# A change to a kernel

A Trainium2 kernel in raw Bass. Each change is traced through the code before it is run; then its result is given, and at the end why.

## The inputs

From the reference program:

~~~python
D_MODEL = 1024
BATCH = 1
SEQ = 256
DEPTH = 2
DEC_BATCH = 8
DEC_SEQ = 16
PAST_LEN = 512
CHUNK = 64
QBLK = 128
N_MIXERS = 2
N_MLA = (DEPTH + 1) // 2
N_RET = DEPTH // 2
MLA_HEADS = D_MODEL // 128
QK_NOPE = 128
QK_ROPE = 64
V_HEAD = 128
Q_LORA = 3 * D_MODEL // 8
KV_LORA = D_MODEL // 4
MLA_SCALE = (QK_NOPE + QK_ROPE) ** -0.5
RET_HEADS = 4
RET_DK = D_MODEL // RET_HEADS
RET_DV = 2 * D_MODEL // RET_HEADS
FFN_DIM = 256 * ((8 * D_MODEL // 3 + 255) // 256)
EPS = 1e-6
ROPE_THETA = 10000.0
kernel_name = 'mla_retention_macaron_stream_step'
_drawn_inputs = setup_inputs
def setup_inputs(seed: int = 0) -> dict:
    key = jax.random.key(seed)
    ks = iter(jax.random.split(key, 40))
    D, F = D_MODEL, FFN_DIM
    def nrm(shape, scale=1.0):
        return jax.random.normal(next(ks), shape, jnp.float32) * scale
    def gain(shape):
        return 1.0 + 0.01 * jax.random.normal(next(ks), shape, jnp.float32)
    return {
        'x_prompt': nrm((BATCH, SEQ, D)),
        'x_sample': nrm((DEC_BATCH, DEC_SEQ, D)),
        'cache_ckv': nrm((N_MLA, DEC_BATCH, PAST_LEN, KV_LORA)),
        'cache_kpe': nrm((N_MLA, DEC_BATCH, PAST_LEN, QK_ROPE)),
        'state_ret': nrm((N_RET, DEC_BATCH, RET_HEADS, RET_DK, RET_DV)),
        'norm_ffn1': gain((DEPTH, D)),
        'w_ffn1_gate': nrm((DEPTH, D, F), D ** -0.5),
        'w_ffn1_up': nrm((DEPTH, D, F), D ** -0.5),
        'w_ffn1_down': nrm((DEPTH, F, D), F ** -0.5),
        'norm_mix': gain((DEPTH, D)),
        'w_dq': nrm((N_MLA, D, Q_LORA), D ** -0.5),
        'q_norm': gain((N_MLA, Q_LORA)),
        'w_uq': nrm((N_MLA, Q_LORA, MLA_HEADS * (QK_NOPE + QK_ROPE)), Q_LORA ** -0.5),
        'w_dkv': nrm((N_MLA, D, KV_LORA + QK_ROPE), D ** -0.5),
        'kv_norm': gain((N_MLA, KV_LORA)),
        'w_uk': nrm((N_MLA, KV_LORA, MLA_HEADS, QK_NOPE), KV_LORA ** -0.5),
        'w_uv': nrm((N_MLA, KV_LORA, MLA_HEADS, V_HEAD), KV_LORA ** -0.5),
        'w_o_mla': nrm((N_MLA, MLA_HEADS * V_HEAD, D), (MLA_HEADS * V_HEAD) ** -0.5),
        'w_ret_in': nrm((N_RET, D, 2 * RET_HEADS * RET_DK + 2 * RET_HEADS * RET_DV), D ** -0.5),
        'ret_gn': gain((N_RET, RET_HEADS * RET_DV)),
        'w_ret_out': nrm((N_RET, RET_HEADS * RET_DV, D), (RET_HEADS * RET_DV) ** -0.5),
        'norm_ffn2': gain((DEPTH, D)),
        'w_ffn2_gate': nrm((DEPTH, D, F), D ** -0.5),
        'w_ffn2_up': nrm((DEPTH, D, F), D ** -0.5),
        'w_ffn2_down': nrm((DEPTH, F, D), F ** -0.5),
        'norm_final': gain((D,)),
    }
def setup_inputs(seed=0):
    import zlib
    import numpy as np
    out = dict(_drawn_inputs(seed))
    spreads = {}
    factors = {'norm_ffn1': 6.905,
     'norm_mix': 3.635,
     'q_norm': 8.0,
     'kv_norm': 5.83,
     'ret_gn': 64.0,
     'norm_ffn2': 21.911,
     'norm_final': 31.365}
    for name, (base, spread) in spreads.items():
        noise = np.random.default_rng([zlib.crc32(name.encode()), seed]).standard_normal(out[name].shape)
        drawn = base * np.exp(spread * noise) if base else spread * noise
        out[name] = jnp.asarray(drawn.astype(out[name].dtype))
    for name, factor in factors.items():
        out[name] = (out[name] * factor).astype(out[name].dtype)
    return out
~~~

## The kernel

This version passes the check below. Parts that the changes do not touch are left out, as marked.

~~~python
import math
from contextlib import ExitStack
import concourse.bass as bass
import numpy as np
from concourse import mybir
from concourse.alu_op_type import AluOpType as ALU
F32 = mybir.dt.float32
F32R = mybir.dt.float32r
ACT = mybir.ActivationFunctionType
AX = mybir.AxisListType
P = 128
D_MODEL, SEQ, DEPTH, DEC_BATCH, DEC_SEQ, PAST_LEN = 1024, 256, 2, 8, 16, 512
CHUNK, QBLK = 64, 128
MLA_HEADS, NOPE, ROPE, Q_LORA, KV_LORA = D_MODEL // 128, 128, 64, 3 * D_MODEL // 8, D_MODEL // 4
MLA_SCALE = (NOPE + ROPE) ** -0.5
RET_HEADS = 4
RET_DK, RET_DV = D_MODEL // RET_HEADS, 2 * D_MODEL // RET_HEADS
FFN_DIM = 256 * ((8 * D_MODEL // 3 + 255) // 256)
EPS = 1e-6
ROPE_THETA = 10000.0
T = SEQ + DEC_BATCH * DEC_SEQ
TT = T // P
KD = D_MODEL // P
KF = FFN_DIM // P
KQ = Q_LORA // P
KV = KV_LORA // P
# ... lines 27 to 33 left out
KV_GAIN = Q_GAIN + KQ
RET_GAIN = KV_GAIN + KV
NG = RET_GAIN + RET_HEADS * RET_DV // P
N_NORMS = 3 * DEPTH + 1
STORES = 3 * TT
def stream_kernel(nc, a, out):
    ctx = ExitStack()
    with ctx:
        def sb(name, shape, dt=F32, where=ctx):
            return where.enter_context(nc.sbuf_tensor(name, shape, dt))
# ... lines 44 to 49 left out
        def sem(name):
            if name not in sems:
                sems[name] = ctx.enter_context(nc.semaphore(name))
            return sems[name]
        X = sb("X", [P, KD, T])
        XH = sb("XH", [P, KD, T], F32R)
        XL = sb("XL", [P, KD, T], F32R)
        RAW = sb("RAW", [P, 2, SLOT])
        WH = sb("WH", [P, 2, SLOT], F32R)
        WL = sb("WL", [P, 2, SLOT], F32R)
        gains = sb("gains", [P, NG])
        ident = sb("ident", [P, P])
        ones = sb("ones", [P, P])
        rsb = sb("rsb", [P, T + TT])
# ... lines 64 to 67 left out
        bank = [ctx.enter_context(nc.psum_tensor(f"bank{i}", [P, 512], F32)) for i in range(8)]
        gate_ps, up_ps, down_ps, norm_ps, misc_ps = bank[0:2], bank[2:4], bank[4:6], bank[6], bank[7]
# ... lines 70 to 72 left out
            gs = sb("gs", [P, 2, T], F32, r)
# ... lines 74 to 82 left out
        hi_done, lo_done, multiplied = sem("hi_done"), sem("lo_done"), sem("multiplied")
# ... lines 84 to 108 left out
        def product(pe, ps, w, k, xh, xl, first, last):
            wh, wl = w(WH, k), w(WL, k)
            pe.matmul(ps, wh, xh, start=first, stop=False)
            pe.matmul(ps, wh, xl, start=False, stop=False)
            return pe.matmul(ps, wl, xh, start=False, stop=last)
# ... lines 114 to 196 left out
                self.gate_done, self.scaled = sem("gate_done"), sem("gate_scaled")
# ... lines 198 to 200 left out
            def slot(self, c):
                return c % 2
# ... lines 203 to 356 left out
                sp.dma_start(dst, ytok[:, t, :]).then_inc(sem("stored"), 16)
# ... lines 358 to 404 left out
        class Mla:
# ... lines 406 to 409 left out
            def look_act(self, act, q):
                c = self.c0 + q + 2
                if self.widths[q + 2]:
                    split_hi(act, c, c % 2, c // 2, self.widths[q + 2])
            def look_dve(self, dve, q):
                if self.widths[q + 2]:
                    split_lo(dve, self.c0 + q + 2, (self.c0 + q) % 2, self.widths[q + 2])
# ... lines 417 to 450 left out
                                sp.dma_start(dst, tok[:, t, lo:hi]).then_inc(sem("stored"), 16)
# ... lines 452 to 584 left out
                def turn(h):
                    pe.wait_ge(sem("m_pr"), 2 * (h + 1))
                    if h < 2:
                        pe.wait_ge(sem("m_tok"), TT)
                    if h >= 2:
                        pe.wait_ge(sem("m_prT"), h - 1)
                    for i in range(SC // P):
                        mm = pe.transpose(down_ps[h % 2][:, i * P:(i + 1) * P], pr[:, h % 2, i * P:(i + 1) * P], ident[:, :])
                    mm.then_inc(sem("m_prTurned"), 1)
# ... lines 594 to 655 left out
                def turn(b):
                    pe.wait_ge(sem("m_ps"), b + 1)
                    if b == 0:
                        pe.wait_ge(sem("m_ol"), MLA_HEADS)
                    if b >= 1:
                        pe.wait_ge(sem("m_psT"), 2 * b)
                    for k in range(NC + 1):
                        ps = down_ps[1][:, k * P:(k + 1) * P] if k < NC else norm_ps[:, 0:P]
                        mm = pe.transpose(ps, ps_[:, b % 2, k * P:(k + 1) * P], ident[:, :])
                    mm.then_inc(sem("m_psTurned"), 1)
# ... lines 666 to 692 left out
            def act(self, act):
# ... lines 694 to 714 left out
                for i in range(MLA_HEADS + 3):
# ... lines 716 to 725 left out
                    if 0 <= h < MLA_HEADS:
# ... lines 727 to 730 left out
                        for blk in range(NP):
                            n = (blk + 1) * QBLK
                            act.activation(pr[:, h % 2, at:at + n], up_ps[h % 2][:, at:at + n], ACT.Exp,
                                           bias=stat[:, h % 2, 2 + blk:3 + blk], scale=MLA_SCALE,
                                           accum_out=stat[:, h % 2, 4 + blk:5 + blk]).then_inc(sem("m_exp"), 1)
# ... lines 736 to 748 left out
                for i in range(DEC_BATCH + 3):
# ... lines 750 to 757 left out
                    if 0 <= b < DEC_BATCH:
                        act.wait_ge(sem("m_snegmax"), b + 1)
                        act.wait_ge(sem("m_zero"), b + 1)
                        act.activation(ps_[:, b % 2, PAST], up_ps[1][:, :], ACT.Exp, bias=stat[:, b % 2, 2:3], scale=MLA_SCALE,
                                       accum_out=stat[:, b % 2, 4:5]).then_inc(sem("m_sexp"), 1)
                        at = PAST_LEN + b * DEC_SEQ
                        act.activation(ps_[:, b % 2, at:at + DEC_SEQ], down_ps[0][:, 0:DEC_SEQ], ACT.Exp,
                                       bias=stat[:, b % 2, 2:3], scale=MLA_SCALE,
                                       accum_out=stat[:, b % 2, 5:6]).then_inc(sem("m_sexp"), 1)
# ... lines 767 to 779 left out
                act.wait_ge(sem("stored"), 16 * 2 * TT)
# ... lines 781 to 784 left out
            def dve(self, dve):
                c0 = self.c0
# ... lines 787 to 819 left out
                for g in range(4):
                    q = 3 + g
                    for part in range(3):
                        dve.wait_ge(*((multiplied, c0 + q + 1) if part == 2 else (sem("m_part0"), 3 + 2 * g + part + 1)))
                        dst = qn[:, 2 * g + part, :] if part < 2 else pe_raw[:, :]
# ... lines 825 to 834 left out
                for i in range(MLA_HEADS + 3):
# ... lines 836 to 841 left out
                    if 0 <= h < MLA_HEADS:
                        dve.wait_ge(sem("m_scores"), h + 1)
                        at = 0
# ... lines 845 to 855 left out
                        at = 0
# ... lines 857 to 861 left out
                for i in range(DEC_BATCH + 3):
                    b = i
                    if b < DEC_BATCH:
# ... lines 865 to 867 left out
                        dve.tensor_copy(kt[0:ROPE, b % 2, KV, :], up_ps[0][0:ROPE, :]).then_inc(sem("m_kt_dve"), 1)
# ... lines 869 to 875 left out
                    if 0 <= b < DEC_BATCH:
                        st = stat[:, b % 2, :]
                        dve.wait_ge(sem("m_sscores"), b + 1)
                        dve.tensor_reduce(st[:, 0:1], up_ps[1][:, :], AX.X, ALU.max).then_inc(sem("m_smax"), 1)
                        dve.tensor_reduce(st[:, 1:2], down_ps[0][:, 0:DEC_SEQ], AX.X, ALU.max).then_inc(sem("m_smax"), 1)
                        dve.wait_ge(sem("m_smax"), 3 * b + 2)
                        dve.tensor_tensor(st[:, 3:4], st[:, 0:1], st[:, 1:2], ALU.max).then_inc(sem("m_smax"), 1)
                        dve.wait_ge(sem("m_smax"), 3 * b + 3)
                        dve.tensor_scalar(st[:, 2:3], st[:, 3:4], -MLA_SCALE, None, ALU.mult).then_inc(sem("m_snegmax"), 1)
                        dve.wait_ge(sem("m_sexp"), 2 * (b + 1))
                        dve.tensor_tensor(st[:, 6:7], st[:, 4:5], st[:, 5:6], ALU.add).then_inc(sem("m_sinv"), 1)
                        dve.wait_ge(sem("m_sinv"), 2 * b + 1)
                        dve.reciprocal(st[:, 7:8], st[:, 6:7]).then_inc(sem("m_sinv"), 1)
                        dve.wait_ge(sem("m_sinv"), 2 * b + 2)
                        dve.tensor_scalar(ps_[:, b % 2, :], ps_[:, b % 2, :], st[:, 7:8], None, ALU.mult).then_inc(sem("m_ps"), 1)
                for i in range(2):
                    dve.wait_ge(sem("m_oh"), MLA_HEADS + i + 1)
                    dve.tensor_tensor(XL[:, 4 * i:4 * i + 4, SEQ:T], down_ps[i][:, :].rearrange("p (h n) -> p h n", h=4),
                                      XH[:, 4 * i:4 * i + 4, SEQ:T].bitcast(F32), ALU.subtract).then_inc(sem("m_ol"), 1)
                for g in range(KD // 2):
                    for part in range(2):
                        m = 2 * g + part
                        dve.wait_ge(*((multiplied, c0 + 7 + g + 1) if part else (sem("m_o_part0"), g + 1)))
# ... lines 899 to 901 left out
                dve.wait_ge(sem("stored"), 16 * 2 * TT)
# ... lines 903 to 905 left out
            def pool(self, pool):
                pool.wait_ge(multiplied, self.c0)
# ... lines 908 to 911 left out
                for name, src, n, total, ready in (("q", cq, KQ, acc_q, 0), ("kv", ckv, KV, acc_kv, KQ)):
                    for t in range(n):
# ... lines 914 to 916 left out
                        dst = sq[:, 0, :] if t else total[:, :]
                        pool.tensor_tensor(dst, src[:, t, :], src[:, t, :], ALU.mult)\
                            .then_inc(sem(f"m_sq_{name}" if t else f"m_acc_{name}"), 1)
                        if t:
                            pool.wait_ge(sem(f"m_sq_{name}"), t)
                            pool.tensor_tensor(total[:, :], total[:, :], sq[:, 0, :], ALU.add).then_inc(sem(f"m_acc_{name}"), 1)
                pool.wait_ge(sem("m_rope"), 3 + 3 * 4)
                pool.tensor_copy(qps[:, :, :, :], qp[:, :, SEQ:T].rearrange("p h (b q) -> p b h q", b=DEC_BATCH))\
                    .then_inc(sem("m_qps"), 1)
                for b in range(DEC_BATCH):
                    if b == 0:
                        pool.wait_ge(sem("m_prT"), MLA_HEADS)
                        pool.wait_ge(sem("m_ol"), MLA_HEADS)
                    if b >= 2:
                        pool.wait_ge(sem("m_psTurned"), b - 1)
# ... lines 932 to 938 stand in the diff
        with ExitStack() as r:
            rtab = sb("rtab", [P, 2, T], F32, r)
            rturn = sb("rturn", [P, 2, T], F32, r)
            hc = sb("hc", [P, HC], F32, r)
            rot4 = sb("rot4", [P, 4, T], F32, r)
            qT = sb("qT", [P, D, T], F32, r)
            kT = sb("kT", [P, D, T], F32, r)
            kz = sb("kz", [P, 4, RET_DK], F32, r)
            vt = sb("vt", [P, TT, HV], F32, r)
# ... lines 948 to 956 stand in the diff
            zf = sb("zf", [P, 2, T], F32, r)
            zh = sb("zh", [P, E, T], F32R, r)
# ... lines 959 to 969 stand in the diff
            def look_dve(self, dve, h, q):
                split_lo(dve, self.c0 + q + 2 + self.PER * h, (self.c0 + q) % 2, SLOT)
            def sp(self, sp):
                win = a["w_ret_in"][0].rearrange("(k p) n -> p k n", p=P)
                wout = a["w_ret_out"][0].rearrange("(k p) n -> p k n", p=P)
                first, second = (0, KD * P), (KD * P, 2 * KD * P)
                k0, v0 = RET_HEADS * RET_DK, 2 * RET_HEADS * RET_DK
                g0 = v0 + RET_HEADS * HV
                def chunk(h, q, pieces):
# ... lines 979 to 997 stand in the diff
                    for j in range(2):
                        chunk(h, 4 + j, tiles(h * HV + (g0 + j * 2 * P)))
# ... lines 1000 to 1021 stand in the diff
            def pe(self, pe):
                pe.wait_ge(sem("xl"), KD * (self.s + 1))
                norm_sum_pe(pe, self.s)
                with pe.Fori(0, RET_HEADS) as h:
                    self.pe_head(pe, h)
            def pe_head(self, pe, h):
                c = self.c0 + self.PER * h
                def slot(q):
                    return (self.c0 + q) % 2
                def columns(q, banks, free=None):
                    pe.wait_ge(lo_done, c + (q + 1))
                    if free:
                        pe.wait_ge(*free)
                    for part, ps in enumerate(banks):
                        for k in range(KD):
                            mm = product(pe, ps[:, 0:T], lambda W, k: W[:, slot(q), (part * KD + k) * P:(part * KD + k + 1) * P],
                                         k, XH[:, k, :], XL[:, k, :], k == 0, k == KD - 1)
                        mm.then_inc(multiplied if part else sem("r_part"), 1)
                def values(q, banks, free=None):
                    pe.wait_ge(lo_done, c + (q + 1))
                    if free:
                        pe.wait_ge(*free)
                    for t, ps in enumerate(banks):
                        for k in range(KD):
                            wh, wl = WH[:, slot(q), k * 2 * P:(k + 1) * 2 * P], WL[:, slot(q), k * 2 * P:(k + 1) * 2 * P]
                            xh, xl = XH[:, k, t * P:(t + 1) * P], XL[:, k, t * P:(t + 1) * P]
                            pe.matmul(ps[:, 0:2 * P], xh, wh, start=(k == 0), stop=False)
# ... lines 1049 to 1125 stand in the diff
                for m in range(KD):
                    norm_tile_act(act, self.s + 1, m, gain(KD * (self.s + 1) + m), self.x_base)
                norm_root_act(act, self.s + 1)
            def act_head(self, act, h):
# ... lines 1130 to 1170 stand in the diff
                    dve.wait_ge(self.stored[i], 16)
                    ins = dve.tensor_tensor(rturn[:, i, :], rtab[:, i, :], rsb[:, 0:T], ALU.mult)
                    ins.then_inc(sem("r_rturn"), 1)
                dve.wait_ge(sem("r_rturn"), 2)
                dve.tensor_copy(rst[:, 2, 3:4], ones[:, 0:1]).then_inc(self.x_done, 1)
                with dve.Fori(0, RET_HEADS) as h:
                    self.dve_head(dve, h)
                for m in range(KD):
                    norm_tile_dve(dve, self.s + 1, m, gain(KD * (self.s + 1) + m))
                norm_root_dve(dve, self.s + 1)
            def dve_head(self, dve, h):
                c = self.c0 + self.PER * h
                cos, sin = rturn[:, 0, :], rturn[:, 1, :]
                for i in range(2):
# ... lines 1185 to 1260 stand in the diff
                        pool.tensor_tensor(dst[:, 1, :], rot4[:, 1, :], rot4[:, 3, :], ALU.add).then_inc(sem("r_T"), 1)
                        if i == 0:
# ... lines 1263 to 1272 stand in the diff
        c_last = c_ret + Retention.PER * RET_HEADS
        whole, half = (SLOT, SLOT), (0, 0)
        phases = [Ffn(0, 0, 1, 0, 0, whole), Mla(1, c_mla, whole), Ffn(1, 0, 2, 2, c_mla + Mla.N_CHUNKS, whole),
                  Ffn(2, 1, 1, 3, c_mla + Mla.N_CHUNKS + C, whole), Retention(4, c_ret), Ffn(3, 1, 2, 5, c_last, half)]
        block = ctx.enter_context(nc.Block())
        @block.sync
# ... lines 1279 to 1286 stand in the diff
                if isinstance(ph, Retention):
                    ph.sp_end(sp)
            sp.wait_ge(sem("stored"), 16 * STORES)
        @block.gpsimd
        def _(pool):
            start_pool(pool)
            norm_sums_pool(pool, 0)
            for ph in phases:
# ... lines 1295 to 1313 left out
def constants():
# ... lines 1315 to 1320 left out
    turn, half = np.zeros((P, P), f), ROPE // 2
# ... lines 1322 to 1325 left out
    cos, sin = angles(ROPE)
    mla = np.concatenate([turn, np.tile(cos, (4, 1)), np.tile(sin, (4, 1))], axis=1)
    lg = np.log(f(1.0) - f(2.0) ** (-5.0 - np.arange(RET_HEADS, dtype=f))).astype(f).astype(np.float64)
    scale = RET_DK ** -0.5
# ... lines 1330 to 1364 left out
~~~

## The check

Each version is built for the chip and then run in the instruction-level simulator with its race detector on. The run must end, and the outputs must be finite and agree with the reference within bounds. A version can fail by a data race, a semaphore race, a deadlock, NaN or inf, wrong values, a read of memory that it has not written, or a refusal by the build. The simulator fills memory that was never written with NaN and refuses most reads of bytes that still belong to an earlier tile.

## Change 1, to the kernel above

~~~diff
--- before.py
+++ after.py
@@ -932,7 +932,9 @@
                     pool.memset(ps_[:, b % 2, NEW], 0.0).then_inc(sem("m_zero"), 1)
                 norm_sums_pool(pool, self.s + 1)
         HV, E, D = RET_DV, RET_DV // P, RET_DK // P
-        ST_SLOTS = 4
+        PAIR = 2 * DEC_SEQ
+        PAIRS = DEC_BATCH // 2
+        N_NEW = D * (DEC_BATCH + 1)
         HC = 4 * P + P + 8
         DECAY, XI, ZETA = slice(0, 4 * P), slice(4 * P, 5 * P), 5 * P
         G16 = ZETA + 4
@@ -948,9 +950,8 @@
             gt = sb("gt", [P, 2, T], F32, r)
             sg = sb("sg", [P, E, T], F32, r)
             at_ = sb("at_", [P, 4 * P], F32, r)
-            qz = sb("qz", [P, D, DEC_BATCH * (P + DEC_SEQ)], F32, r)
-            st = sb("st", [P, ST_SLOTS, D, HV], F32, r)
-            ns = sb("ns", [P, 2, D, HV], F32, r)
+            qz = sb("qz", [P, D, DEC_BATCH * PAIR], F32, r)
+            st = sb("st", [P, DEC_BATCH, D, HV], F32, r)
             nsp = sb("nsp", [P, D, HV], F32, r)
             on = sb("on", [P, TT, HV], F32, r)
             rst = sb("rst", [P, 3, 4], F32, r)
@@ -959,11 +960,20 @@
             zl = sb("zl", [P, E, T], F32R, r)
         class Retention:
             PER = 8
-            STORES = (16 * (DEC_BATCH // 2 + 1), 16 * (DEC_BATCH // 2))
+            STORES = (16 * PAIRS, 16 * (PAIRS + 1))
             def __init__(self, s, c0):
                 self.s, self.c0 = s, c0
                 self.stored = (sem("r_stored0"), sem("r_stored1"))
+                self.st_in = (sem("r_st_in0"), sem("r_st_in1"))
                 self.x_base = 1 + KD * (RET_HEADS - 1)
+            Q_BANKS, K_BANKS = (bank[1], bank[7]), (bank[2], bank[3])
+            V_BANKS = ((bank[0], bank[4], bank[5]), (bank[6], bank[1], bank[7]))
+            TURNED_K, SCORES = (bank[2], bank[2], bank[3]), bank[4]
+            O_BANKS = (bank[5], bank[6], bank[7])
+            G_BANKS = (bank[0], bank[1], bank[0], bank[1])
+            NEW_BANKS = (bank[2:6] * 3) + [bank[2], bank[3], bank[4], bank[6], bank[7], bank[1]]
+            TURNED_O = (bank[6], bank[7], bank[0], bank[5])
+            OUT_BANKS = (bank[0], bank[5], bank[2], bank[3], bank[4], bank[6], bank[0], bank[5])
             def look_act(self, act, h, q):
                 c, s = self.c0 + q + 2, (self.c0 + q) % 2
                 split_hi(act, c + self.PER * h, s, c // 2 + self.PER // 2 * h, SLOT)
@@ -979,19 +989,9 @@
                     load(sp, self.c0 + q + self.PER * h, (self.c0 + q) % 2, pieces)
                 def tiles(col):
                     return [(first, win[:, :, bass.ds(col, P)]), (second, win[:, :, bass.ds(col + P, P)])]
-                def head_of(x, h):
-                    return x.rearrange("h (d p) e -> p (h d) e", p=P)[:, bass.ds(h * D, D), :]
-                def state(src, b):
-                    sp.dma_start(st[:, b % ST_SLOTS, :, :], src).then_inc(sem(f"r_st_in{b % ST_SLOTS}"), 16)
                 with sp.Fori(0, RET_HEADS) as h:
                     chunk(h, 0, tiles(h * RET_DK))
                     chunk(h, 1, tiles(h * RET_DK + k0))
-                    tables = a["c_ret"][:, bass.ds(h * HC, HC)]
-                    old = [head_of(a["state_ret"][0, b], h) for b in range(DEC_BATCH)]
-                    sp.wait_ge(self.x_done, KD * h + 1)
-                    sp.dma_start(hc[:, :], tables).then_inc(sem("r_hc_in"), 16)
-                    for b in range(ST_SLOTS):
-                        state(old[b], b)
                     for j in range(2):
                         w = win[:, :, bass.ds(h * HV + (v0 + j * 2 * P), 2 * P)]
                         chunk(h, 2 + j, [(first, w[:, 0:KD // 2, :]), (second, w[:, KD // 2:KD, :])])
@@ -1000,22 +1000,9 @@
                     for j in range(2):
                         w = wout[:, :, j * 4 * P:(j + 1) * 4 * P]
                         chunk(h, 6 + j, [(first, w[:, bass.ds(h * E, E // 2), :]), (second, w[:, bass.ds(h * E + E // 2, E // 2), :])])
-                    dst = head_of(out["new_state_prompt"][0, 0], h)
-                    new = [head_of(out["new_state_sample"][0, b], h) for b in range(DEC_BATCH)]
-                    sp.wait_ge(sem("r_ns"), 18 * h + 2)
-                    sp.dma_start(dst, nsp[:, :, :]).then_inc(self.stored[0], 16)
-                    for b in range(DEC_BATCH):
-                        sp.wait_ge(sem("r_ns"), 18 * h + (2 + 2 * (b + 1)))
-                        sp.dma_start(new[b], ns[:, b % 2, :, :]).then_inc(self.stored[b % 2], 16)
-                        if b + ST_SLOTS < DEC_BATCH:
-                            state(old[b + ST_SLOTS], b + ST_SLOTS)
             @property
             def x_done(self):
                 return sem(f"x_ready{self.s + 1}")
-            def sp_start(self, sp):
-                sp.wait_ge(multiplied, self.c0)
-                for i in range(2):
-                    sp.dma_start(rtab[:, i, :], a["c_rtab"][:, i * T:(i + 1) * T]).then_inc(self.stored[i], 16)
             def sp_end(self, sp):
                 for i in range(2):
                     sp.wait_ge(self.stored[i], self.STORES[i] * RET_HEADS + 16)
@@ -1049,77 +1036,104 @@
                             pe.matmul(ps[:, 0:2 * P], xh, wl, start=False, stop=False)
                             mm = pe.matmul(ps[:, 0:2 * P], xl, wh, start=False, stop=(k == KD - 1))
                         mm.then_inc(multiplied if t == TT - 1 else sem("r_part"), 1)
+                columns(0, self.Q_BANKS)
                 pe.wait_ge(self.x_done, KD * h + 1)
-                columns(0, (gate_ps[0], up_ps[0]))
-                columns(1, (gate_ps[1], up_ps[1]))
-                values(2, (down_ps[0], down_ps[1], norm_ps))
-                values(3, (gate_ps[0], up_ps[0], misc_ps), (sem("r_rot"), 8 * h + 4))
-                columns(4, (gate_ps[1], up_ps[1]), (sem("r_rot"), 8 * h + 8))
-                columns(5, (down_ps[0], down_ps[1]), (sem("r_v"), 6 * h + 3))
+                columns(1, self.K_BANKS)
+                values(2, self.V_BANKS[0])
+                values(3, self.V_BANKS[1], (sem("r_rot"), 8 * h + 4))
                 pe.wait_ge(sem("r_T"), 4 * h + 4)
-                pe.wait_ge(sem("r_v"), 6 * h + 6)
-                for t in range(TT):
-                    ps = (norm_ps, norm_ps, misc_ps)[t]
+                for t, ps in enumerate(self.TURNED_K):
                     for d in range(D):
                         at = (t % 2 * D + d) * P
                         mm = pe.transpose(ps[:, at:at + P], kT[:, d, t * P:(t + 1) * P], ident[:, :])
                 mm.then_inc(sem("r_k_turned"), 1)
+                pe.wait_ge(sem("r_v"), 6 * h + 2)
                 for at, ks, qs in ((0, slice(0, P), slice(0, SEQ)), (2 * P, slice(P, SEQ), slice(P, SEQ)),
                                    (3 * P, slice(SEQ, T), slice(SEQ, T))):
                     n = qs.stop - qs.start
                     for d in range(D):
-                        mm = pe.matmul(gate_ps[0][:, at:at + n], kT[:, d, ks], qT[:, d, qs], start=(d == 0), stop=(d == D - 1))
+                        mm = pe.matmul(self.SCORES[:, at:at + n], kT[:, d, ks], qT[:, d, qs], start=(d == 0), stop=(d == D - 1))
                 mm.then_inc(sem("r_scores"), 1)
+                o0, o1, os = self.O_BANKS
+                pe.wait_ge(sem("r_v"), 6 * h + 6)
+                pe.wait_ge(sem("r_qz"), D * h + D)
+                for odd in range(2):
+                    pe.wait_ge(self.st_in[odd], 16 * PAIRS * h + 16 * PAIRS)
+                    for d in range(D):
+                        for j in range(PAIRS):
+                            b = 2 * j + odd
+                            pe.matmul(os[j * PAIR:(j + 1) * PAIR, :], qz[:, d, b * PAIR:(b + 1) * PAIR], st[:, b, d, :],
+                                      start=(odd == 0 and d == 0), stop=False)
                 pe.wait_ge(sem("r_at"), h + 1)
-                pe.matmul(up_ps[0][:, :], at_[:, 0:P], vt[:, 0, :], start=True, stop=True)
-                pe.wait_ge(sem("r_gt"), 4 * h + 4)
-                pe.matmul(gate_ps[1][:, :], at_[:, P:2 * P], vt[:, 0, :], start=True, stop=False)
-                pe.matmul(gate_ps[1][:, :], at_[:, 2 * P:3 * P], vt[:, 1, :], start=False, stop=True).then_inc(sem("r_o"), 1)
-                ring = (norm_ps, misc_ps, down_ps[0])
-                pe.wait_ge(sem("r_kz"), 4 * h + 4)
+                pe.matmul(os[:, :], at_[:, 3 * P:4 * P], vt[:, 2, :], start=False, stop=True)
+                pe.matmul(o0[:, :], at_[:, 0:P], vt[:, 0, :], start=True, stop=True)
+                pe.matmul(o1[:, :], at_[:, P:2 * P], vt[:, 0, :], start=True, stop=False)
+                pe.matmul(o1[:, :], at_[:, 2 * P:3 * P], vt[:, 1, :], start=False, stop=True).then_inc(sem("r_o"), 1)
+                def new_states(part):
+                    odd, d = part // D, part % D
+                    if part == 0:
+                        pe.wait_ge(sem("r_kz"), 4 * h + 4)
+                        pe.wait_ge(sem("r_on"), TT * h + 1)
+                    for j in range(PAIRS):
+                        n = PAIRS * part + j
+                        if part:
+                            pe.wait_ge(sem("r_ns"), N_NEW * h + (n - PAIRS + 1))
+                        if part == 3 and j == 3:
+                            pe.wait_ge(sem("r_z"), E * h + 1)
+                        rows = slice(j * PAIR, (j + 1) * PAIR)
+                        pe.matmul(self.NEW_BANKS[n][:, :], kz[rows, 2 + odd, d * P:(d + 1) * P], vt[rows, 2, :],
+                                  start=True, stop=True).then_inc(sem("r_new"), 1)
+                def gate(n):
+                    q, part = 4 + n // 2, n % 2
+                    if part == 0:
+                        pe.wait_ge(lo_done, c + (q + 1))
+                    if n >= 2:
+                        pe.wait_ge(sem("r_gt"), E * h + (n - 1))
+                    for k in range(KD):
+                        mm = product(pe, self.G_BANKS[n][:, 0:T], lambda W, k: W[:, slot(q), (part * KD + k) * P:(part * KD + k + 1) * P],
+                                     k, XH[:, k, :], XL[:, k, :], k == 0, k == KD - 1)
+                    mm.then_inc(multiplied if part else sem("r_part"), 1)
+                def turn(e):
+                    for t in range(TT):
+                        mm = pe.transpose(self.TURNED_O[e][:, t * P:(t + 1) * P], on[:, t, e * P:(e + 1) * P], ident[:, :])
+                    mm.then_inc(sem("r_o_turned"), 1)
+                for n in range(3):
+                    gate(n)
+                    new_states(n)
+                pe.wait_ge(sem("r_on"), TT * h + TT)
+                turn(0)
+                turn(1)
+                gate(3)
+                pe.wait_ge(sem("r_gt"), E * h + 3)
+                turn(2)
+                pe.wait_ge(sem("r_ns"), N_NEW * h + 3 * PAIRS)
+                turn(3)
+                new_states(3)
                 for d in range(D):
+                    if d == 0:
+                        pe.wait_ge(sem("r_z"), E * h + 2)
+                    else:
+                        pe.wait_ge(sem("r_gt"), E * h + E)
                     for t in range(2):
-                        mm = pe.matmul(ring[d][:, :], kz[:, t, d * P:(d + 1) * P], vt[:, t, :], start=(t == 0), stop=(t == 1))
+                        mm = pe.matmul(self.NEW_BANKS[4 * PAIRS + d][:, :], kz[:, t, d * P:(d + 1) * P], vt[:, t, :],
+                                       start=(t == 0), stop=(t == 1))
                     mm.then_inc(sem("r_new"), 1)
-                so = down_ps[1]
-                pe.matmul(so[:, :], at_[:, 3 * P:4 * P], vt[:, 2, :], start=True, stop=False)
-                pe.wait_ge(sem("r_qz"), 2 * h + 2)
-                for b in range(DEC_BATCH):
-                    pe.wait_ge(sem(f"r_st_in{b % ST_SLOTS}"), 16 * (DEC_BATCH // ST_SLOTS) * h + 16 * (b // ST_SLOTS + 1))
-                    for d in range(D):
-                        mm = pe.matmul(so[:, :], qz[:, d, b * P:(b + 1) * P], st[:, b % ST_SLOTS, d, :], start=False,
-                                       stop=(b == DEC_BATCH - 1 and d == D - 1))
-                    if b == DEC_BATCH - 1:
-                        mm.then_inc(sem("r_o"), 1)
-                    rows = slice(b // 2 * 2 * DEC_SEQ, (b // 2 + 1) * 2 * DEC_SEQ)
-                    for d in range(D):
-                        j = 2 + 2 * b + d
-                        if j >= 3:
-                            pe.wait_ge(sem("r_ns"), 18 * h + (j - 2))
-                        pe.matmul(ring[j % 3][:, :], kz[rows, 2 + b % 2, d * P:(d + 1) * P], vt[rows, 2, :],
-                                  start=True, stop=True).then_inc(sem("r_new"), 1)
-                    if b == DEC_BATCH // 2:
-                        self.pe_turn(pe, h, (0, 1))
-                self.pe_turn(pe, h, (2,))
-                for q in (6, 7):
-                    pe.wait_ge(lo_done, c + (q + 1))
-                    banks = (norm_ps, misc_ps, down_ps[0], down_ps[1]) if q == 6 else (gate_ps[0], up_ps[0], gate_ps[1], up_ps[1])
-                    if q == 6:
-                        pe.wait_ge(sem("r_ns"), 18 * h + 18)
-                    for m, ps in enumerate(banks):
-                        for k in range(E):
-                            if q == 6 and m == 0:
-                                pe.wait_ge(sem("r_zl"), E * h + (k + 1))
-                            mm = product(pe, ps[:, 0:T], lambda W, k: W[:, slot(q), (4 * k + m) * P:(4 * k + m + 1) * P],
-                                         k, zh[:, k, :], zl[:, k, :], k == 0, k == E - 1)
-                        mm.then_inc(multiplied if m == 3 else sem("r_out"), 1)
-            def pe_turn(self, pe, h, ts):
-                pe.wait_ge(sem("r_on"), 3 * h + (ts[-1] + 1))
-                for e, ps in enumerate((gate_ps[0], up_ps[0], gate_ps[1], up_ps[1])):
-                    for t in ts:
-                        mm = pe.transpose(ps[:, t * P:(t + 1) * P], on[:, t, e * P:(e + 1) * P], ident[:, :])
-                    if ts[-1] == TT - 1:
-                        mm.then_inc(sem("r_o_turned"), 1)
+                for m, ps in enumerate(self.OUT_BANKS):
+                    q = 6 + m // 4
+                    if m % 4 == 0:
+                        pe.wait_ge(lo_done, c + (q + 1))
+                    if m == 0:
+                        pe.wait_ge(sem("r_z"), E * h + 3)
+                    if m == 2:
+                        pe.wait_ge(sem("r_ns"), N_NEW * h + N_NEW)
+                    if m >= 6:
+                        pe.wait_ge(self.x_done, KD * h + (m - 6 + 2))
+                    for k in range(E):
+                        if m == 0:
+                            pe.wait_ge(sem("r_zl"), E * h + (k + 1))
+                        mm = product(pe, ps[:, 0:T], lambda W, k: W[:, slot(q), (4 * k + m % 4) * P:(4 * k + m % 4 + 1) * P],
+                                     k, zh[:, k, :], zl[:, k, :], k == 0, k == E - 1)
+                    mm.then_inc(multiplied if m % 4 == 3 else sem("r_out"), 1)
             def act(self, act):
                 with act.Fori(0, RET_HEADS) as h:
                     self.act_head(act, h)
@@ -1130,41 +1144,48 @@
                 c = self.c0 + self.PER * h
                 self.look_act(act, h, 0)
                 self.look_act(act, h, 1)
-                for j in range(2):
-                    for t, ps in enumerate((down_ps[0], down_ps[1], norm_ps) if j == 0 else (gate_ps[0], up_ps[0], misc_ps)):
+                def value_tiles(j):
+                    for t, ps in enumerate(self.V_BANKS[j]):
                         if t < TT - 1:
                             act.wait_ge(sem("r_part"), 8 * h + (2 + 2 * j + t + 1))
                         else:
                             act.wait_ge(multiplied, c + (2 + j + 1))
                         act.activation(vt[:, t, j * 2 * P:(j + 1) * 2 * P], ps[:, 0:2 * P], ACT.Copy,
                                        scale=rsb[:, T + t:T + t + 1]).then_inc(sem("r_v"), 1)
-                    self.look_act(act, h, 2 + j)
-                for e in range(E):
+                def silu(e):
                     act.wait_ge(sem("r_gt"), E * h + (e + 1))
                     act.activation(sg[:, e, :], gt[:, e % 2, :], ACT.Silu).then_inc(sem("r_sg"), 1)
-                    if e % 2:
-                        self.look_act(act, h, 4 + e // 2)
+                def z_hi(e):
+                    act.wait_ge(sem("r_z"), E * h + (e + 1))
+                    act.activation(zh[:, e, :], zf[:, e % 2, :], ACT.Copy).then_inc(sem("r_zh"), 1)
+                value_tiles(0)
+                self.look_act(act, h, 2)
+                value_tiles(1)
                 act.wait_ge(sem("r_hc_in"), 16 * h + 16)
                 act.wait_ge(sem("r_k_turned"), h + 1)
-                for i, src in enumerate((norm_ps[:, 0:RET_DK], norm_ps[:, RET_DK:2 * RET_DK], misc_ps[:, 0:RET_DK], misc_ps[:, 0:RET_DK])):
+                t0, t1, ts = (ps[:, at:at + RET_DK] for ps, at in zip(self.TURNED_K, (0, RET_DK, 0)))
+                for i, src in enumerate((t0, t1, ts, ts)):
                     act.activation(kz[:, i, :], src, ACT.Copy, scale=hc[:, ZETA + i:ZETA + i + 1]).then_inc(sem("r_kz"), 1)
-                def normalise(ts, o, v):
-                    banks = (up_ps[0], gate_ps[1], down_ps[1])
-                    act.wait_ge(sem("r_o"), 2 * h + o)
-                    for t in ts:
-                        act.activation(on[:, t, :], banks[t][:, :], ACT.Square, accum_out=rst[:, 0, t:t + 1]).then_inc(sem("r_sq"), 1)
-                    act.wait_ge(sem("r_var"), 4 * h + v)
-                    act.activation(rst[:, 2, ts[0]:ts[-1] + 1], rst[:, 1, ts[0]:ts[-1] + 1], ACT.Sqrt).then_inc(sem("r_root"), 1)
-                    act.wait_ge(sem("r_root"), 2 * h + o)
-                    for t in ts:
-                        act.activation(on[:, t, :], banks[t][:, :], ACT.Copy, scale=rst[:, 2, t:t + 1]).then_inc(sem("r_on"), 1)
-                normalise((0, 1), 1, 2)
-                normalise((2,), 2, 4)
-                for e in range(E):
-                    act.wait_ge(sem("r_z"), E * h + (e + 1))
-                    act.activation(zh[:, e, :], zf[:, e % 2, :], ACT.Copy).then_inc(sem("r_zh"), 1)
-                self.look_act(act, h, 6)
-                self.look_act(act, h, 7)
+                self.look_act(act, h, 3)
+                act.wait_ge(sem("r_o"), h + 1)
+                for t in range(TT):
+                    act.activation(on[:, t, :], self.O_BANKS[t][:, :], ACT.Square, accum_out=rst[:, 0, t:t + 1]).then_inc(sem("r_sq"), 1)
+                act.wait_ge(sem("r_var"), 2 * h + 2)
+                act.activation(rst[:, 2, 0:TT], rst[:, 1, 0:TT], ACT.Sqrt).then_inc(sem("r_root"), 1)
+                act.wait_ge(sem("r_root"), h + 1)
+                for t in range(TT):
+                    act.activation(on[:, t, :], self.O_BANKS[t][:, :], ACT.Copy, scale=rst[:, 2, t:t + 1]).then_inc(sem("r_on"), 1)
+                silu(0)
+                silu(1)
+                self.look_act(act, h, 4)
+                silu(2)
+                z_hi(0)
+                z_hi(1)
+                silu(3)
+                z_hi(2)
+                z_hi(3)
+                for q in (5, 6, 7):
+                    self.look_act(act, h, q)
             def dve(self, dve):
                 dve.wait_ge(sem("rs"), self.s + 1)
                 for i in range(2):
@@ -1185,76 +1206,92 @@
                     dve.wait_ge(sem("r_part"), 8 * h + (i + 1))
                     if i:
                         dve.wait_ge(sem("r_T"), 4 * h + 2)
-                    dve.tensor_tensor(rot4[:, 0, :], gate_ps[i][:, 0:T], cos, ALU.mult).then_inc(sem("r_rot"), 1)
-                    dve.tensor_tensor(rot4[:, 1, :], gate_ps[i][:, 0:T], sin, ALU.mult).then_inc(sem("r_rot"), 1)
+                    x1, x2 = (self.Q_BANKS, self.K_BANKS)[i]
+                    dve.tensor_tensor(rot4[:, 0, :], x1[:, 0:T], cos, ALU.mult).then_inc(sem("r_rot"), 1)
+                    dve.tensor_tensor(rot4[:, 1, :], x1[:, 0:T], sin, ALU.mult).then_inc(sem("r_rot"), 1)
                     dve.wait_ge(multiplied, c + (i + 1))
-                    dve.tensor_tensor(rot4[:, 2, :], up_ps[i][:, 0:T], sin, ALU.mult).then_inc(sem("r_rot"), 1)
-                    dve.tensor_tensor(rot4[:, 3, :], up_ps[i][:, 0:T], cos, ALU.mult).then_inc(sem("r_rot"), 1)
+                    dve.tensor_tensor(rot4[:, 2, :], x2[:, 0:T], sin, ALU.mult).then_inc(sem("r_rot"), 1)
+                    dve.tensor_tensor(rot4[:, 3, :], x2[:, 0:T], cos, ALU.mult).then_inc(sem("r_rot"), 1)
                     self.look_dve(dve, h, i)
                 self.look_dve(dve, h, 2)
+                dve.wait_ge(sem("r_hc_in"), 16 * h + 16)
+                dve.wait_ge(sem("r_scores"), h + 1)
+                dve.tensor_tensor(at_[:, :], self.SCORES[:, :], hc[:, DECAY], ALU.mult).then_inc(sem("r_at"), 1)
                 self.look_dve(dve, h, 3)
-                for e in range(E):
+                dve.wait_ge(sem("r_sq"), TT * h + TT)
+                dve.tensor_scalar(rst[:, 1, 0:TT], rst[:, 0, 0:TT], 1.0 / HV, EPS, ALU.mult, ALU.add).then_inc(sem("r_var"), 1)
+                dve.wait_ge(sem("r_var"), 2 * h + 1)
+                dve.reciprocal(rst[:, 1, 0:TT], rst[:, 1, 0:TT]).then_inc(sem("r_var"), 1)
+                def gate(e):
                     if e % 2:
                         dve.wait_ge(multiplied, c + (4 + e // 2 + 1))
                     else:
                         dve.wait_ge(sem("r_part"), 8 * h + (6 + e // 2 + 1))
                     if e >= 2:
                         dve.wait_ge(sem("r_sg"), E * h + (e - 1))
-                    ps = (gate_ps[1], up_ps[1], down_ps[0], down_ps[1])[e]
-                    dve.tensor_tensor(gt[:, e % 2, :], ps[:, 0:T], rsb[:, 0:T], ALU.mult).then_inc(sem("r_gt"), 1)
-                    if e % 2:
-                        self.look_dve(dve, h, 4 + e // 2)
-                dve.wait_ge(sem("r_hc_in"), 16 * h + 16)
-                dve.wait_ge(sem("r_scores"), h + 1)
-                dve.tensor_tensor(at_[:, :], gate_ps[0][:, :], hc[:, DECAY], ALU.mult).then_inc(sem("r_at"), 1)
-                def variance(t0, t1, v):
-                    dve.wait_ge(sem("r_sq"), 3 * h + t1)
-                    dve.tensor_scalar(rst[:, 1, t0:t1], rst[:, 0, t0:t1], 1.0 / HV, EPS, ALU.mult, ALU.add).then_inc(sem("r_var"), 1)
-                    dve.wait_ge(sem("r_var"), 4 * h + v)
-                    dve.reciprocal(rst[:, 1, t0:t1], rst[:, 1, t0:t1]).then_inc(sem("r_var"), 1)
-                variance(0, 2, 1)
-                ring = (norm_ps, misc_ps, down_ps[0])
-                for j in range(18):
-                    dve.wait_ge(sem("r_new"), 18 * h + (j + 1))
-                    if j < 2:
-                        if j == 0:
-                            dve.wait_ge(self.stored[0], self.STORES[0] * h + 16)
-                        dve.tensor_copy(nsp[:, j, :], ring[j][:, :]).then_inc(sem("r_ns"), 1)
-                        continue
-                    b, d = j // 2 - 1, j % 2
-                    if b >= 1 and d == 0:
-                        dve.wait_ge(self.stored[b % 2], self.STORES[b % 2] * h + 16 * (b // 2 + (2, 1)[b % 2]))
-                    dve.scalar_tensor_tensor(ns[:, b % 2, d, :], st[:, b % ST_SLOTS, d, :], hc[:, G16:G16 + 1], ring[j % 3][:, :],
-                                             ALU.mult, ALU.add).then_inc(sem("r_ns"), 1)
-                variance(2, 3, 3)
-                for e in range(E):
+                    dve.tensor_tensor(gt[:, e % 2, :], self.G_BANKS[e][:, 0:T], rsb[:, 0:T], ALU.mult).then_inc(sem("r_gt"), 1)
+                def new_states(part):
+                    odd, d = part // D, part % D
+                    for j in range(PAIRS):
+                        n = PAIRS * part + j
+                        dve.wait_ge(sem("r_new"), N_NEW * h + (n + 1))
+                        old = st[:, 2 * j + odd, d, :]
+                        dve.scalar_tensor_tensor(old, old, hc[:, G16:G16 + 1], self.NEW_BANKS[n][:, :],
+                                                 ALU.mult, ALU.add).then_inc(sem("r_ns"), 1)
+                def z(e):
                     dve.wait_ge(sem("r_o_turned"), E * h + (e + 1))
+                    dve.wait_ge(sem("r_sg"), E * h + (e + 1))
                     if e >= 2:
                         dve.wait_ge(sem("r_zl"), E * h + (e - 1))
-                    ps = (gate_ps[0], up_ps[0], gate_ps[1], up_ps[1])[e]
-                    dve.scalar_tensor_tensor(zf[:, e % 2, :], ps[:, 0:T], gains[:, bass.ds(E * h + (RET_GAIN + e), 1)], sg[:, e, :],
-                                             ALU.mult, ALU.mult).then_inc(sem("r_z"), 1)
-                    if e >= 1:
-                        self.dve_zl(dve, h, e - 1)
-                self.dve_zl(dve, h, E - 1)
-                for q in (6, 7):
-                    banks = (norm_ps, misc_ps, down_ps[0], down_ps[1]) if q == 6 else (gate_ps[0], up_ps[0], gate_ps[1], up_ps[1])
-                    for m, ps in enumerate(banks):
-                        if m < 3:
-                            dve.wait_ge(sem("r_out"), 6 * h + (3 * (q - 6) + m + 1))
-                        else:
-                            dve.wait_ge(multiplied, c + (q + 1))
-                        mm = 4 * (q - 6) + m
-                        dve.tensor_tensor(X[:, mm, :], X[:, mm, :], ps[:, 0:T], ALU.add).then_inc(self.x_done, 1)
-                    self.look_dve(dve, h, q)
+                    dve.scalar_tensor_tensor(zf[:, e % 2, :], self.TURNED_O[e][:, 0:T], gains[:, bass.ds(E * h + (RET_GAIN + e), 1)],
+                                             sg[:, e, :], ALU.mult, ALU.mult).then_inc(sem("r_z"), 1)
+                for e in range(2):
+                    gate(e)
+                    new_states(e)
+                self.look_dve(dve, h, 4)
+                gate(2)
+                new_states(2)
+                z(0)
+                z(1)
+                self.dve_zl(dve, h, 0)
+                self.dve_zl(dve, h, 1)
+                gate(3)
+                z(2)
+                z(3)
+                self.dve_zl(dve, h, 2)
+                self.dve_zl(dve, h, 3)
+                new_states(3)
+                dve.wait_ge(self.stored[1], self.STORES[1] * h + 16)
+                for d in range(D):
+                    n = 4 * PAIRS + d
+                    dve.wait_ge(sem("r_new"), N_NEW * h + (n + 1))
+                    dve.tensor_copy(nsp[:, d, :], self.NEW_BANKS[n][:, :]).then_inc(sem("r_ns"), 1)
+                self.look_dve(dve, h, 5)
+                for m, ps in enumerate(self.OUT_BANKS):
+                    if m % 4 < 3:
+                        dve.wait_ge(sem("r_out"), 6 * h + (3 * (m // 4) + m % 4 + 1))
+                    else:
+                        dve.wait_ge(multiplied, c + (6 + m // 4 + 1))
+                    dve.tensor_tensor(X[:, m, :], X[:, m, :], ps[:, 0:T], ALU.add).then_inc(self.x_done, 1)
+                    if m % 4 == 3:
+                        self.look_dve(dve, h, 6 + m // 4)
             def dve_zl(self, dve, h, e):
                 dve.wait_ge(sem("r_zh"), E * h + (e + 1))
                 dve.tensor_tensor(zl[:, e, :], zf[:, e % 2, :], zh[:, e, :].bitcast(F32), ALU.subtract).then_inc(sem("r_zl"), 1)
             def pool(self, pool):
                 pool.wait_ge(multiplied, self.c0)
+                for i in range(2):
+                    pool.dma_start(rtab[:, i, :], a["c_rtab"][:, i * T:(i + 1) * T]).then_inc(self.stored[i], 16)
                 pool.memset(qz[:, :, :], 0.0).then_inc(sem("r_zero"), 1)
                 pool.wait_ge(sem("r_zero"), 1)
+                def head_of(x, h):
+                    return x.rearrange("h (d p) e -> p (h d) e", p=P)[:, bass.ds(h * D, D), :]
                 with pool.Fori(0, RET_HEADS) as h:
+                    pool.dma_start(hc[:, :], a["c_ret"][:, bass.ds(h * HC, HC)]).then_inc(sem("r_hc_in"), 16)
+                    for odd in range(2):
+                        pool.wait_ge(self.stored[odd], self.STORES[odd] * h + 16)
+                        for b in range(odd, DEC_BATCH, 2):
+                            pool.dma_start(st[:, b, :, :], head_of(a["state_ret"][0, b], h)).then_inc(self.st_in[odd], 16)
                     for i, dst in enumerate((qT, kT)):
                         pool.wait_ge(sem("r_rot"), 8 * h + (4 * i + 4))
                         pool.tensor_tensor(dst[:, 0, :], rot4[:, 0, :], rot4[:, 2, :], ALU.subtract).then_inc(sem("r_T"), 1)
@@ -1263,10 +1300,17 @@
                             pool.wait_ge(sem("r_hc_in"), 16 * h + 16)
                             pool.wait_ge(sem("r_T"), 4 * h + 2)
                             for d in range(D):
-                                pool.tensor_tensor(qz[:, d, :].rearrange("p (b n) -> p b n", n=P + DEC_SEQ)[:, :, 0:DEC_SEQ],
-                                                   qT[:, d, SEQ:T].rearrange("p (b n) -> p b n", n=DEC_SEQ),
-                                                   hc[:, XI].rearrange("p (b n) -> p b n", n=DEC_SEQ), ALU.mult)\
-                                    .then_inc(sem("r_qz"), 1)
+                                def runs(x, n):
+                                    return x.rearrange("p (j e n) -> p j e n", e=n, n=DEC_SEQ)
+                                pool.tensor_tensor(runs(qz[:, d, :], 4)[:, :, 0:4:3, :], runs(qT[:, d, SEQ:T], 2),
+                                                   runs(hc[:, XI], 2), ALU.mult).then_inc(sem("r_qz"), 1)
+                    for odd in range(2):
+                        pool.wait_ge(sem("r_ns"), N_NEW * h + 2 * PAIRS * (odd + 1))
+                        for b in range(odd, DEC_BATCH, 2):
+                            pool.dma_start(head_of(out["new_state_sample"][0, b], h), st[:, b, :, :])\
+                                .then_inc(self.stored[odd], 16)
+                    pool.wait_ge(sem("r_ns"), N_NEW * h + N_NEW)
+                    pool.dma_start(head_of(out["new_state_prompt"][0, 0], h), nsp[:, :, :]).then_inc(self.stored[1], 16)
                 norm_sums_pool(pool, self.s + 1, self.x_base)
         C = 2 * KD + KF
         c_mla, c_ret = C, 3 * C + Mla.N_CHUNKS
@@ -1279,8 +1323,6 @@
         def _(sp):
             start_sp(sp)
             for ph in phases:
-                if isinstance(ph, Retention):
-                    ph.sp_start(sp)
                 ph.sp(sp)
             end_sp(sp)
             for ph in phases:
~~~

### Trace

**Step 1. Hunks in order.**
- Constants: `ST_SLOTS` goes; `PAIR`=32, `PAIRS`=4, `N_NEW`=18 arrive (D=2, E=4, TT=3).
- Buffers: `qz` shrinks to [P,2,256], `st` holds all 8 batches, `ns` goes.
- Class head: `STORES`=(64, 80), `st_in`, bank tables.
- `sp`: loses table, state and result DMAs, and `sp_start`.
- `pe_head`: `columns(0)` moves ahead of the `x_done` wait; new banks; quadrant outputs for `os`; new states interleaved with gates and transposes.
- `act_head`, `dve_head`: reordered; `st` updated in place.
- `pool`: issues `rtab`, `hc`, `st` loads and result stores; `qz` layout changes.

**Step 2. Space.** `qz` goes from 9216 to 2048 bytes, `st` from 16384 to 32768, and `ns` (8192) leaves, so growth is 1024 bytes. The printed Retention buffers now total about 103 KB and the printed global buffers about 89 KB if SLOT is 2048, well below the usable 208 KiB. The left-out globals are unseen.

**Step 3. Is the `qz` layout right?** `runs(qz[:, d, :], 4)[:, :, 0:4:3, :]` splits 256 columns into j=4, e=4, n=16 and takes e=0 and e=3. For j=0, batch 0 sits at columns 0..15 and batch 1 at 48..63. The matmul takes `b*PAIR:(b+1)*PAIR`: b=0 uses 0..31 (query in rows 0..15), b=1 uses 32..63 (query in rows 16..31). For j=3, b=7 uses 224..255 with data at 240..255. The other columns come from the memset, ordered by `r_zero`. The sources are [4,2,16], matching shape, with three free dimensions.

**Step 4. Do the `os` groups clear each other?** The first writes, odd=0, d=0, have `start=True`, one per 32-partition quadrant of bank 7. The Trainium skill's PSUM page says the zero region is the bank over the written quadrants only, so j=1 does not clear j=0. Later writes and the full `at_[:, 3 * P:4 * P]` matmul have `start=False` and accumulate. All use K=128, so no different row tiles meet in this bank. Outputs start at 0, 32, 64, 96, legal column positions on the TensorE page.

**Step 5. Early banks.**
- `columns(0)` writes banks 1 and 7 before `x_done`. For h≥1, bank 7 was n=16 and bank 1 n=17; PE waited `r_ns` for all 18 at m==2, and neither is in `OUT_BANKS`.
- For h=0, bank 1 was a gate bank of the previous FFN. Bank 7 would matter if `norm_sum_pe` used `misc_ps`; its body is left out.
- K banks 2, 3 and V banks 0, 4, 5 follow `x_done` ≥ 8h+1, so all output adds of the earlier head are done. V banks 6, 1, 7 follow `r_rot` 8h+4, which frees 1 and 7.
- Turned K in 2 and 3 follows `r_T` 4h+4, which needs all eight rotations. Scores in 4 follow `r_v` 6h+2. O banks 5, 6, 7 follow `r_v` 6h+6.

**Step 6. New-state banks.** n=0..3 use 2, 3, 4, 5: `r_kz` frees 2 and 3, `r_at` frees 4, `r_on` 3h+1 frees 5. n=4 waits for 1, so n=0 has left bank 2; n=12 waits for 9. n=15 uses bank 6 after `r_z` 1, the reader of `TURNED_O[0]`. n=16 uses 7 after `r_z` 2; n=17 uses 1 after `r_gt` 4. Turn 2 uses bank 0 after `r_gt` 3; turn 3 uses 5 after `r_ns` 12. Output m=0 uses 0 after `r_z` 3. Does m=1 in bank 5 lack a wait? The m=0 loop waits `r_zl` through 4, which implies z(3) read bank 5. m=6 and m=7 wait `x_done` 8h+2 and 8h+3, the adds of m=0 and m=1.

**Step 7. Deadlock, one head.** PE: gate 0, new 0, gate 1, new 1, gate 2, new 2, turns 0 and 1, gate 3, turns 2 and 3, new 3, prompt, outputs. DVE: gate 0, new 0, gate 1, new 1, look 4, gate 2, new 2, z0, z1, zl0, zl1, gate 3, z2, z3, zl2, zl3, new 3. ACT: silu 0, silu 1, look 4, silu 2, z_hi 0 and 1, silu 3, z_hi 2 and 3, looks 5 to 7.
- DVE look 4 needs ACT look 4, after silu 1, needing `r_gt` 2 from gate 1, already issued.
- zl0 needs z_hi(0), after silu 2 and gate 2, both earlier.
- gate 3 needs PE past turn 1, which needs new 2 consumed and `r_on`.
- z3 needs silu 3, after `r_gt` 4 and z_hi(1).
- Chunk 7 comes from look 5, before DVE's output adds; PE needs it only at m=4.
No cycle appears. `split_hi` and `split_lo` bodies are left out.

**Step 8. Counts.** `r_part`: 1+1+2+2+2=8. `multiplied`: 8 per head. `r_out`: 6. `r_qz`: 2. `r_var`: 2. `r_ns`: 16+2=18; stores wait for 8, 16 and 18, matching even, odd and prompt.

**Step 9. DMA semaphores.** `st_in[odd]` gets four 16s per head and PE waits for all 64(h+1). `stored[0]` has 16 for `rtab` plus 64 per head; `stored[1]` 16 plus 80. Could head h's odd stores meet DVE's `stored[1]` wait of 80h+16 instead of the earlier prompt store? Pool passes that same value before loading the odd `st` batches, and odd stores come after. The full earlier count has arrived, which closes the question. At the end `sp_end` expects 272 and 336, matching.

**Step 10. Reuse across heads.** `st` is reloaded only after its stores. DVE's in-place write uses the same access pattern for input and output, after `r_new`, which PE raises after its `st` reads. `hc` is rewritten after `r_ns` 18: DVE's decay use, ACT's kz use and Pool's XI use all precede that through `r_at`, `r_kz` and `r_qz`. `nsp` is guarded by `stored[1]`. `gt` slots at the next head follow z2 and z3, which waited for `r_sg` 3 and 4; `zf`, `kz`, `vt` and `on` follow PE order and the semaphores after it.

**Step 11. First and last head.** At h=0, `hc` and `st` no longer wait for `x_done`, but Pool waits `multiplied` ≥ c0 like `rtab` and the `qz` memset; the preceding FFN's matmul operands are finished by then. After h=3, are the last reads of `st` by stores ordered before Ffn(3) overlays the region? No printed line on ACT, DVE or PE waits for those stores; only `sp_end` does, at the end. The earlier version left the last `ns` and `nsp` stores in the same state. Ffn's buffers and waits are left out, so this stays open. The stores are issued before a long run of output products, so values should survive.

**Step 12. Forecast.** No printed line shows a fault. The riskiest new access is the in-place update of `st` with stores and reloads from it, closed by the `r_ns` and `stored` waits. The residual risks are the handover to Ffn(3) and bank 7 at h=0, both resting on unseen lines. A pass is expected; a data race would be the likeliest failure.

Verdict before the run: it passes the check (chance of passing: 71 in 100).

### Result

The version failed with a data race.

~~~text
RaceCondition: Single-core race (core 0)
WRITE(gs) without proper synchronization with prior op READ(st) that updates r_stored1 to 304, but this WRITE only waited on r_stored1 >= 256. The prior op is SDMA packets on SWDGE queue 0 (qPoolDynamic) engines 0,1,2,3,4,5,6,7,8,9,10,11,12,13,14,15 (#71 on engine 0).
Prior Instruction I-806 :  PL DMACopy out=[dt.float32@new_state_sample_dram_set:R[Pool_tmp_760][[512, 128], [65536, 2], [1, 512]], R64[Pool_bcreg1_lo:Pool_bcreg1_hi]] in=[dt.float32@st_set+5120:[[8192, 128], [512, 2], [1, 512]], R64[Pool_bcreg1_lo:Pool_bcreg1_hi]] queue=qPoolDynamic mode=Copy oob_is_err=True cce_op=AluOpType.bypass single_packet=False ant_dge_precooked=False  update:S[r_stored1]+=16
Current Instruction I-3160 : DVE TensorTensor wait:S[gate_done]>=R[DVE_tmp_3157] out=[dt.float32@gs_set:[[768, 128], [1, 384]]] in=[dt.float32@bank0_set:[[512, 128], [1, 384]], dt.float32@rsb_set:[[387, 128], [1, 384]]] op=AluOpType.mult  update:S[gate_scaled]++1
~~~

## Trying a fix

Step 11 left this handover open. `gs` overlays `st`; 304 is batch 5's store (`st_set+5120`) at h=3, 256 is DVE's own wait, 80*3+16. A DVE wait for both full totals, 272 and 336, before the closing norm covers every store, the prompt's included.

~~~diff
--- before.py
+++ after.py
@@ -1197,4 +1197,6 @@
                 with dve.Fori(0, RET_HEADS) as h:
                     self.dve_head(dve, h)
+                for i in range(2):
+                    dve.wait_ge(self.stored[i], self.STORES[i] * RET_HEADS + 16)
                 for m in range(KD):
                     norm_tile_dve(dve, self.s + 1, m, gain(KD * (self.s + 1) + m))
~~~

DVE now writes `gs` only after all increments of both semaphores. The stores need only `r_ns`, which DVE raises inside the loop, so the wait cannot deadlock, and the totals equal those in `sp_end`. Other engines' writes in `Ffn(3)` likely follow through `xl`, which comes after this wait. No space is added. The remaining risk is a left-out write that precedes `xl`, or wrong values that the race hid. Chance of passing: 88 in 100.

The patched version passed the check.

The run confirms that the missing order was the fault; the patched version was not run on a chip. The patch cures it and keeps the change's parts, but DVE's closing norm work can no longer overlap the last stores. That `xl` orders other engines rests on left-out lines. The stores also stand behind Pool's waits on `stored`, `r_rot`, `r_hc_in` and `r_T` in that head, all met without this wait.

## Why change 1 failed

To a compute engine, a DMA's full completion count shows that it has finished with its source, by the Trainium skill's DMA page, and DVE had only waited on `r_stored1` >= 256 while this store updates it to 304. Before the change `st` was only loaded, with ordered compute readers; the stores read `ns` and `nsp`. DVE did not await the last two `ns` stores. A chip has the same missing order and could store overwritten state, though timing may hide it (not run).

The trace in hindsight. Step 11 reached the place, then excused it by "The earlier version left the last `ns` and `nsp` stores in the same state" and by "issued before a long run of output products, so values should survive". The first is false for `nsp`, whose last store the earlier DVE did await in reusing `ns`, and it ignores that the change moves the stores from SP's queue to Pool's. The second treats elapsed time as order. Step 12's "No printed line shows a fault" therefore misleads: the printed lines show the missing wait, though not the addresses that put `gs` on `st`.

The printed code offered the check: Mla has `wait_ge(sem("stored"), 16 * 2 * TT)` near the end of both its ACT and DVE programs, while Retention had nothing alike until the patched version, and `gs = sb("gs", [P, 2, T], F32, r)` is scoped memory. Counting `stored[1]` past DVE's last wait gives 80 increments outstanding. Step 9's counts were right, but they covered only reuse between heads and the final `sp_end`. Step 7 has a harmless slip: PE's turn 1 needs `r_on` and new 2 issued, not "new 2 consumed".

To carry over. When a change makes a scoped buffer the source of output DMAs, check that each engine writing the next phase's overlay is ordered, by its own wait or through another engine's, after the last stores' full count. Earlier issue and intervening work do not count as completion.
